# A change to a kernel

A Trainium2 kernel in raw Bass. Each change is traced through the code before it is run; then its result is given, and at the end why.

## The inputs

From the reference program:

~~~python
D_MODEL = 1024
BATCH = 1
SEQ = 256
DEPTH = 2
CHUNK = 64
CONV_CH = 512
CONV_WIDTH = 3
GLA_HEADS = 4
GLA_DK = 64
GLA_DV = 128
GLA_KW = GLA_HEADS * GLA_DK
GLA_VW = GLA_HEADS * GLA_DV
GATE_RANK = 16
GATE_NORMALIZER = 16.0
GATE_LOG_MIN = -1.0
MIX_WIDTH = CONV_CH + GLA_VW
IN_WIDTH = 3 * CONV_CH + 2 * GLA_KW + 2 * GLA_VW + GATE_RANK
IN_SPLITS = (
    CONV_CH,
    2 * CONV_CH,
    3 * CONV_CH,
    3 * CONV_CH + GLA_KW,
    3 * CONV_CH + 2 * GLA_KW,
    3 * CONV_CH + 2 * GLA_KW + GLA_VW,
    3 * CONV_CH + 2 * GLA_KW + 2 * GLA_VW,
)
D_FF = 2816
N_EXPERTS = 8
TOP_K = 2
D_FF_EXPERT = 2816
N_DENSE = (DEPTH + 1) // 2
N_MOE = DEPTH // 2
DEEPNORM_ALPHA = (2.0 * DEPTH) ** 0.25
DEEPNORM_BETA = (8.0 * DEPTH) ** -0.25
LN_EPS = 1e-5
RMS_EPS = 1e-6
N_A = DEPTH // 2
N_B = DEPTH - N_A
PLE_DIM = 256
FOX_HEADS = 16
FOX_HEAD_DIM = D_MODEL // FOX_HEADS
FOX_IN = 3 * D_MODEL + FOX_HEADS
FOX_GATE_BIAS = 3.0
MLA_HEADS = 16
QK_NOPE_DIM = 128
BLOCK_Q = 128
def setup_inputs(seed=0):
    out = dict(first_inputs(seed))
    for name, value in second_inputs(seed + 1).items():
        if name != "x":
            out[name + "_2"] = value
    return out
def setup_inputs(seed=0):
    import zlib
    import numpy as np
    out = dict(_drawn_inputs(seed))
    spreads = {}
    factors = {'gk_b': 8.0,
     'gla_norm_w': 5.828,
     'ple_b_gate_2': 8.0,
     'fox_b_f_2': 44.576,
     'mla_q_norm_2': 8.0,
     'kv_norm_2': 8.0}
    for name, (base, spread) in spreads.items():
        noise = np.random.default_rng([zlib.crc32(name.encode()), seed]).standard_normal(out[name].shape)
        drawn = base * np.exp(spread * noise) if base else spread * noise
        out[name] = __import__('jax').numpy.asarray(drawn.astype(out[name].dtype))
    for name, factor in factors.items():
        out[name] = (out[name] * factor).astype(out[name].dtype)
    return out
~~~

## The kernel

This version passes the check below. Parts that the changes do not touch are left out, as marked.

~~~python
from contextlib import ExitStack
from functools import partial
import numpy as np
import concourse.bass as bass
from concourse import mybir
F32 = mybir.dt.float32
F32R = mybir.dt.float32r
U32 = mybir.dt.uint32
ALU = mybir.AluOpType
ACT = mybir.ActivationFunctionType
AX = mybir.AxisListType
P = 128
S = 256
T = S // P
D = 1024
KD = D // P
# ... lines 17 to 23 left out
KW = HEADS * DK
VW = HEADS * DV
RANK = 16
# ... lines 27 to 40 left out
FOX_D = 64
# ... lines 42 to 44 left out
VH = 128
# ... lines 46 to 49 left out
RW = 2
# ... lines 51 to 55 left out
WCOLS = 512
# ... lines 57 to 80 left out
ADA_ROWS = 24
# ... lines 82 to 121 left out
    half = ROPE // 2
# ... lines 123 to 128 left out
class Tally:
    DELTA = {
# ... lines 131 to 136 stand in the diff
        "out2": dict(w=4, acc=2, lo=16, lin=12),
        "ln": dict(dve=2, pool=2, free=1, src=2, ln=1),
        "trs8": dict(tg=4, act=4),
        "ffn": dict(g=2 * NU, tg=NU + 1, w=NU, d=NU, act=3 * NU + 1, lo=6 * NU),
        "moe": dict(lo=PAIR * PAIRS),
# ... lines 142 to 151 left out
    def after(self, kind):
# ... lines 153 to 158 left out
        new.free, new.src = self.free + e.get("free", 0), self.src + e.get("src", 0)
        new.ln, new.lo = self.ln + e.get("ln", 0), self.lo + e.get("lo", 0)
        new.lin = self.lin + e.get("lin", 0)
        return new
# ... lines 163 to 169 stand in the diff
        plan += [("ada", l + 1)] if l + 1 < DEPTH else []
    for i in range(DEPTH):
        if i:
            plan += [("tr8", "x"), ("kvdown", 0)]
        plan += [("trs8", "x"), ("ffn", ("ffn1", i)), ("ln", ("half", 0))]
        plan += [("kvturn", 0), ("tr8", "x"), ("mla", 0), ("out2", ("mla", 0))] if i else \
                [("trs8", "x"), ("fox", 0), ("out1", ("fox", 0))]
# ... lines 177 to 183 stand in the diff
    plan = stages()
    tallies = [Tally()]
    for kind, _ in plan:
        tallies.append(tallies[-1].after(kind))
    steps = [(kind, arg, t, plan[max(i - 1, 0)][0]) for i, ((kind, arg), t) in enumerate(zip(plan, tallies))]
# ... lines 189 to 197 left out
    tied = {woven(i): i for i in range(len(plan)) if woven(i)}
# ... lines 199 to 202 left out
    def split_early(i):
        kind, _, n, _ = steps[i + 1]
        if kind in ("gla", "fox", "out1", "out2", "ple", "ffn"):
            return kind, n
        return None, None
    with ExitStack() as ctx:
        def sb(name, cols, dt=F32, rows=P):
            return ctx.enter_context(nc.sbuf_tensor(name, [rows, cols], dt))
        def sem(name):
            return ctx.enter_context(nc.semaphore(name))
        G = ctx.enter_context(nc.psum_tensor("G", [P, 2, 512], F32))
        TB = ctx.enter_context(nc.psum_tensor("TB", [P, 2, 512], F32))
        A = ctx.enter_context(nc.psum_tensor("A", [P, 4, 512], F32))
# ... lines 216 to 225 left out
        small = sb("small", 296)
# ... lines 227 to 233 left out
        BIG = 2 * 4096
# ... lines 235 to 237 left out
        def split_tensor(name, cols, at):
            return nc.alloc_sbuf_tensor_at(name, [P, cols], F32R, offset=at)
        uh = split_tensor("u_hi", KD * S, arena_at)
        ul = split_tensor("u_lo", KD * S, arena_at + 4 * 2048)
# ... lines 242 to 261 left out
        ada_rows = sb("ada_rows", 512)
# ... lines 263 to 268 left out
        ident, ones = C("ident"), C("ones")
        def area(at, *shape):
            size = 1
            for s in shape:
                size *= s
            v = arena[:, at:at + size]
            if len(shape) == 2:
                v = v.rearrange("p (a b) -> p a b", a=shape[0])
            if len(shape) == 3:
                v = v.rearrange("p (a b c) -> p a b c", a=shape[0], b=shape[1])
            return v
        uT = area(0, 16, S)
        src = area(4096, T, D)
# ... lines 282 to 290 left out
        mod = area(BIG, 6, D)
# ... lines 292 to 294 left out
        glowT = area(BIG + 13984, S)
        gkw2 = area(BIG + 14240, KW)
        gkb = area(BIG + 14496, KW)
        low_raw = area(BIG + 14752, KD * RANK)
        low_hi = split_tensor("gla_low_hi", KD * RANK, arena_at + 4 * (BIG + 14880))
        low_lo = split_tensor("gla_low_lo", KD * RANK, arena_at + 4 * (BIG + 15008))
# ... lines 301 to 342 left out
        ssq = small[:, 44:52].rearrange("p (t h) -> p t h", t=T)
        dec = small[:, 52:60].rearrange("p (t a c) -> p t a c", t=T, a=2)
        condT = small[:, 60:68]
        one = small[0:1, 68:69]
        c_row = hbuf[0:1, :]
# ... lines 348 to 353 stand in the diff
        top8 = small[:, 160:176].rearrange("p (t e) -> p t e", t=T)
        gap = small[:, 176:178]
        fullest = small[:, 272:273]
        e2 = small[:, 178:180]
        w1 = small[:, 180:182]
# ... lines 359 to 371 left out
        acc_free = sem("acc_free")
# ... lines 373 to 376 left out
        src_ready = sem("src_ready")
# ... lines 378 to 381 left out
        down_full = [sem(f"down_full{i}") for i in range(RD)]
        s_con = sem("con_loaded")
# ... lines 384 to 391 stand in the diff
        c_turned = sem("c_turned")
        one_ready = sem("one_ready")
        dq_done = sem("mla_queries_down")
        dq_read = sem("mla_queries_down_read")
        s_gla = sem("gla_params_loaded")
# ... lines 397 to 400 left out
        gla_low_T = sem("gla_low_read")
# ... lines 402 to 478 left out
        lin_used = sem("lin_used")
# ... lines 480 to 487 stand in the diff
            if isinstance(c, int) and c == 0:
# ... lines 489 to 536 left out
        def flat(ap):
            return {2: lambda a: a, 3: lambda a: a.rearrange("p a b -> p (a b)")}[len(ap.shape)](ap)
# ... lines 539 to 546 left out
        def _(sp):
# ... lines 548 to 556 left out
            def fill(view_k, kt, cols, freed_by):
                w = state_w["w"]
                dst = wide[w % RW][:, 0:kt * cols].rearrange("p (k c) -> p k c", k=kt)
# ... lines 560 to 592 left out
            def mixer_half(l, c, half, n):
# ... lines 594 to 597 left out
                rows = slice(4 * half, 4 * half + 4)
# ... lines 599 to 610 left out
            for index, (kind, arg, n, _) in enumerate(steps):
# ... lines 612 to 660 left out
                elif kind == "moe":
                    gates, ups, dns = I["moe_w_gate"][0], I["moe_w_up"][0], I["moe_w_down"][0]
                    sp.wait_ge(ada_used, ADA_ROWS * DEPTH)
                    def load_piece(p, at):
                        what, e, u, q = PIECES[at]
                        dst, full, j, ring = raw_piece(n, at)
# ... lines 667 to 669 left out
                        if what == "down":
                            row = u * WCOLS + q * P
# ... lines 672 to 717 left out
        def _(pe):
# ... lines 719 to 729 left out
            def mm(o, lhsT, rhs, start, stop):
                return nc.tensor.matmul(o, lhsT, rhs, start=start, stop=stop, skip_group_check=True)
            def tok(t):
                return slice(t * P, (t + 1) * P)
# ... lines 734 to 787 left out
            uhv = uh[:, :].rearrange("p (k s) -> p k s", k=KD)
            ulv = ul[:, :].rearrange("p (k s) -> p k s", k=KD)
            hthv = hth[:, :].rearrange("p (f s) -> p f s", f=2)
            htlv = htl[:, :].rearrange("p (f s) -> p f s", f=2)
            def mm3(o, a_hi, a_lo, b_hi, b_lo, start, stop):
                mm(o, a_hi, b_hi, start, False)
                mm(o, a_hi, b_lo, False, False)
                return mm(o, a_lo, b_hi, False, stop)
# ... lines 796 to 803 left out
            def linear(n, chunks, act_hi, act_lo, kpp, open_chunk, out_of, done, per_bank, turned=(), second_half=None, between=None):
                for c in range(chunks):
                    for q in range(4):
                        pe.wait_ge(lo_ready, n.lo + 4 * c + q + 1)
                        if q == 0:
                            open_chunk(c)
                        hi = l_hi[q % 2][:, :].rearrange("p (k c) -> p k c", k=kpp)
                        lo = l_lo[q % 2][:, :].rearrange("p (k c) -> p k c", k=kpp)
                        if second_half and c == 0 and q < 2:
                            head_products(n, q, second_half, act_hi, act_lo, out_of)
                            continue
                        for kk in range(kpp):
                            k = kpp * q + kk
                            for b in range(2):
                                o = out_of(c, b)
                                start, stop = k == 0, k == 4 * kpp - 1
                                if c in turned:
                                    for f in range(2):
                                        at = slice((2 * b + f) * P, (2 * b + f + 1) * P)
                                        last = mm3(o[:, f * S:(f + 1) * S], hi[:, kk, at], lo[:, kk, at],
                                                   act_hi[:, k, :], act_lo[:, k, :], start and f == 0, stop)
                                else:
                                    last = mm3(o, act_hi[:, k, tok(b)], act_lo[:, k, tok(b)], hi[:, kk, :], lo[:, kk, :],
                                               start, stop)
                                if stop and (per_bank or b):
                                    last.then_inc(done, 1)
                        if q < 3:
                            last.then_inc(lin_used, 1)
                        if between:
                            between(c, q)
# ... lines 834 to 1047 left out
            def run_packed(n):
                def up_piece(p, kind, e, u, q, bank):
                    at = PIECE_AT[kind, e, u, q]
                    pe.wait_ge(lo_ready, n.lo + p * PAIR + at + 1)
                    for kk in range(2):
                        k = 2 * q + kk
                        row = e * 1024 + k * P
# ... lines 1055 to 1183 left out
            def run_all(n, i):
# ... lines 1185 to 1194 left out
                def down_product(e, u):
# ... lines 1196 to 1198 left out
                    for q in range(unit_chunks(u)):
                        at = PIECE_AT["down", e, u, q]
                        pe.wait_ge(lo_ready, i * PAIR + (n.lo + at + 1))
                        for t in range(T):
                            for half in range(2):
                                cols = slice(half * 512, half * 512 + 512)
                                rows = slice(q * S + t * P, q * S + t * P + P)
# ... lines 1206 to 1232 left out
            def ada_product(row, k, bank):
                for j in range(4):
                    last = mm(bank[32 * j:32 * j + 32, :], condT[:, k:k + 1].to_broadcast([P, 32]),
                              row[:, j * 512:(j + 1) * 512], k == 0, k == KD - 1)
                last.then_inc(ada_used, 1)
# ... lines 1238 to 1250 stand in the diff
                wr = wide[w % RW][:, :].rearrange("p (k h d) -> p k h d", k=2, h=8)
                g = n.g + 12 * c
# ... lines 1253 to 1258 left out
            for index, (kind, arg, n, before) in enumerate(steps):
                if kind == "ada":
                    pe.wait_ge(g_read, n.g) if n.g else None
                    if arg == 0:
                        pe.wait_ge(s_c, 16)
                        pe.wait_ge(one_ready, 1)
                        for k in range(KD):
                            last = mm(TB[:, 0, k:k + 1], c_row[:, tok(k)], one, True, True)
# ... lines 1267 to 1272 stand in the diff
                            pe.wait_ge((wide_full, wide_full2)[h % 2][w % RW], NEED_WIDE * (w // RW + 1))
# ... lines 1274 to 1281 stand in the diff
                        kv_up(n, 0)
                    fill = CLOCK_FILL.get(index, (0, 0, 0))
                    pe.wait_ge(g_read, n.g)
                    for t in range(T):
                        keep_clock(fill[t], G[:, 1, :])
                        pe.wait_ge(src_ready, n.src - T + t + 1)
                        for j in range(2):
                            transposes(n.tg + 2 * t + j, [x[:, t, tok(4 * j + k)] for k in range(4)])
                elif kind == "trs8":
# ... lines 1291 to 1296 left out
                    if before == "gla":
                        layer = plan[index - 1][1]
                        pe.wait_ge(g_read, n.g - 2)
                        keep_clock(fill[0], TB[:, (n.tg + 1) % 2, :])
                        for t in range(T):
                            pe.wait_ge(gla_y, T * layer + t + 1)
                            transposes(n.tg + t, [src[:, t, tok(4 + k)] for k in range(4)])
                        for t in range(T):
                            pe.wait_ge(g_read, n.g - 1 + t)
                            transposes(n.tg + T + t, [src[:, t, tok(k)] for k in range(4)])
                        pe.wait_ge(gla_conv_read, T * (layer + 1))
                        pe.wait_ge(ada_rows_ready, 3 * layer + 3)
# ... lines 1309 to 1319 stand in the diff
                        if ple[0] == "ple":
                            pe.wait_ge(s_ple, 48 * (ple[1] + 1))
                            for k in range(2):
                                for t in range(T):
                                    last = nc.tensor.transpose(G[:, 1, tok(2 * k + t)], ptok[:, t, tok(k)], ident)
# ... lines 1325 to 1329 left out
                    for t in range(T):
                        keep_clock(fill[t], spare)
                        pe.wait_ge(src_ready, n.src if t else first)
                        for j in range(groups):
                            transposes(n.tg + groups * t + j, [view[:, t, tok(4 * j + k)] for k in range(4)])
                    keep_clock(fill[2], spare)
                elif kind == "gla":
                    pe.wait_ge(t_evac, n.tg)
# ... lines 1338 to 1349 stand in the diff
                            mm(o, ones[0:1, :], gkb[0:1, :], True, False)
                            last = mm(o, glowT[0:RANK, tok(t)], gkw2[0:RANK, :], False, True)
# ... lines 1352 to 1594 left out
        def _(act):
# ... lines 1596 to 1598 left out
            def link(ins):
                step[0] += 1
                ins.then_inc(act_step, 1)
                act.wait_ge(act_step, step[0])
# ... lines 1603 to 1615 left out
            def attention(n, m, tg0, max0, fox):
                banks = bank_filled(FOX_D if fox else VH)
                for i in range(GROUPS + 5):
# ... lines 1619 to 1629 left out
                    for at, (j, t, b) in enumerate(banks):
                        if j == i - 4:
                            hi, _, bank = heads_halves(fox, t, b)
                            act.wait_ge(acc_done, n.acc + at + 1)
                            nc.scalar.activation(hi, bank, ACT.Copy).then_inc(heads_hi, 1)
                    if i in (GROUPS - 4, GROUPS - 2):
                        linear(m, (int(i == GROUPS - 2),))
            def linear(n, pieces, done=None, done_of=None, ring=(l_hi[0][:, :], l_hi[1][:, :]), slots=range(6)):
                for p in pieces:
                    c, q = divmod(p, 4)
                    w = n.w + slots[c]
                    if q % 2 == 0:
                        half = wide_full2 if q else wide_full
                        act.wait_ge(half[w % RW], NEED_WIDE * (w // RW + 1))
                    depth = len(ring)
                    if p >= depth:
                        last_c, last_q = divmod(p - depth, 4)
                        if last_q == 3:
                            act.wait_ge(done, done_of(last_c))
                        else:
# ... lines 1650 to 1660 stand in the diff
                        w = n.w + j
                        act.wait_ge(wide_full[w % RW], ring_count((c - j) + past, w, RW, NEED_WIDE))
# ... lines 1663 to 1682 left out
                    nc.scalar.activation(to[:, :], raw, ACT.Copy).then_inc(hi_ready, 1)
                return piece
            def run_packed(n, next_piece):
                def round_piece(p, at):
# ... lines 1687 to 1689 left out
                    nc.scalar.activation(w_hi[at % RING][:, :], raw, ACT.Copy).then_inc(hi_ready, 1)
# ... lines 1691 to 1695 left out
                def turned(p, e, u):
# ... lines 1697 to 1756 left out
            def run_all(n, i):
# ... lines 1758 to 1776 left out
                def turned(e, u):
# ... lines 1778 to 1789 left out
            def run_dense(n, tail):
# ... lines 1791 to 1794 left out
                def turned(j, c):
# ... lines 1796 to 1832 left out
            def read_bank(g, dst, cols):
                act.wait_ge(g_done, g + 1)
                nc.scalar.activation(flat(dst), G[:, g % 2, 0:cols], ACT.Copy).then_inc(g_read, 1)
# ... lines 1836 to 1843 left out
            for index, (kind, arg, n, before) in enumerate(steps):
                if kind == "start":
# ... lines 1846 to 1854 stand in the diff
                        if before != "kvdown" and plan[index - 2][0] != "moe":
                            for q in range(4):
# ... lines 1857 to 1859 left out
                    if next_kind == "ple":
                        act.wait_ge(ple_turned, plan[index + 1][1] + 1)
                        nc.scalar.activation(flat(pT), G[:, 1, :], ACT.Copy).then_inc(ple_turned_read, 1)
                    groups = 2
                    dst = uh[:, :].rearrange("p (k s) -> p k s", k=4 * groups)
# ... lines 1865 to 1870 left out
                elif kind in ("out1", "out2"):
                    chunks = 2 if kind == "out1" else 4
                    for p in range(2, 4 * chunks):
# ... lines 1874 to 1881 left out
                        nc.scalar.activation(out_tiles(c == chunks - 1, q)[0][:, :],
                                             wide[w % RW][:, q * 1024:(q + 1) * 1024], ACT.Copy).then_inc(hi_ready, 1)
# ... lines 1884 to 1892 left out
                elif kind == "gla":
                    def log_terms():
# ... lines 1895 to 1898 left out
                        nc.scalar.activation(terms, terms, ACT.Ln, bias=1.0).then_inc(gla_log, 1)
                    def exponentials(t):
# ... lines 1901 to 1903 left out
                        nc.scalar.activation(e3[:, t, 2 * KW:3 * KW], bank[:, 0:KW], ACT.Exp, scale=-1.0).then_inc(gla_exp, 1)
                    def squares(t):
                        act.wait_ge(gla_out, T * arg + t + 1)
                        for h in range(HEADS):
                            last = nc.scalar.activation(hT[:, t * VW + h * DV:t * VW + (h + 1) * DV], A[:, 1 - t, h * DV:(h + 1) * DV], ACT.Square,
# ... lines 1909 to 1915 stand in the diff
                            log_terms()
                        if p == 4:
                            act.wait_ge(gla_dec, arg + 1)
                            nc.scalar.activation(small[:, 52:60], A[:, 0, 0:8], ACT.Exp).then_inc(gla_dec_ready, 1)
# ... lines 1920 to 1922 left out
                        if p == 9:
                            for bank, dst in enumerate((gqT, gkT)):
                                act.wait_ge(gla_turned, 2 * arg + bank + 1)
                                nc.scalar.activation(flat(dst), A[:, bank, :], ACT.Copy).then_inc(gla_turns, 1)
# ... lines 1927 to 1935 left out
                    if arg == 0:
                        act.wait_ge(s_rout, 16)
                        nc.scalar.activation(rout_hi[:, :], routw[:, :], ACT.Copy).then_inc(rout_hi_ready, 1)
# ... lines 1939 to 2009 left out
        def _(pool):
            def bc(row):
                return row.partition_broadcast(P)
            def load_ln(s):
                if s < 2 * DEPTH:
                    name = ("ln1", "ln2")[s % 2]
                    rows = I[f"{name}_g"][s // 2], I[f"{name}_b"][s // 2]
                elif s < 6 * DEPTH:
                    i, j = divmod(s - 2 * DEPTH, 4)
                    rows = I["ln_g_2"][i, j], I["ln_b_2"][i, j]
                else:
                    return
                for half, row in enumerate(rows):
                    pool.dma_start(lnp[:, half * D:(half + 1) * D], bc(row)).then_inc(s_ln, 16)
# ... lines 2024 to 2039 stand in the diff
                pool.dma_start(kept.rearrange("(j c) -> j c", j=4), ada_rows[0:P:32, :]).then_inc(rows_out, 16)
                pool.wait_ge(rows_out, 16 * (2 * l + group))
                for half in range(2):
                    pool.dma_start(mod[:, 2 * group + half, :], bc(kept[half * D:(half + 1) * D])).then_inc(rows_in, 16)
            def load_ple(i):
                pool.dma_start(bgate, bc(I["ple_b_gate_2"][i])).then_inc(s_ple, 16)
                pool.dma_start(ple_proj, I["ple_w_proj_2"][i].rearrange("(k p) c -> p k c", p=P)).then_inc(s_ple, 16)
                pool.dma_start(ptok, I["p_2"][i, 0].rearrange("(t p) c -> p t c", p=P)).then_inc(s_ple, 16)
# ... lines 2048 to 2054 left out
            def link(ins):
                steps_done[0] += 1
                ins.then_inc(pool_step, 1)
                pool.wait_ge(pool_step, steps_done[0])
            def fold(layer, n):
                pool.wait_ge(s_ln, 32 * (n.ln + 1))
                pool.wait_ge(rows_in, 32 * (2 * layer + 2))
                V = nc.gpsimd
                link(V.tensor_scalar(mod[:, 4, :], mod[:, 4, :], 1.0, None, ALU.add))
                link(V.tensor_tensor(mod[:, 0, :], lnp[:, D:2 * D], mod[:, 4, :], ALU.mult))
                link(V.tensor_tensor(mod[:, 3, :], mod[:, 3, :], mod[:, 0, :], ALU.add))
                V.tensor_tensor(mod[:, 4, :], mod[:, 4, :], lnp[:, 0:D], ALU.mult).then_inc(norm_folded, 1)
# ... lines 2067 to 2075 stand in the diff
            load_ln(0)
            pool.dma_start(routw[:, :].rearrange("p (k e) -> p k e", k=KD),
                           I["router_w"][0].rearrange("(k p) e -> p k e", p=P)).then_inc(s_rout, 16)
            pool.wait_ge(s_con, 16)
            for index, (kind, arg, n, _) in enumerate(steps):
# ... lines 2081 to 2086 left out
                elif kind == "ln":
# ... lines 2088 to 2091 left out
                    pool.wait_ge(src_ready, n.src + (4 if folded else 2))
                    if folded:
# ... lines 2094 to 2102 stand in the diff
                    if n.ln == 2 * DEPTH - 1:
                        pool.dma_start(qnw, bc(I["mla_q_norm_2"][0])).then_inc(s_attn, 16)
                        pool.dma_start(kvnw, bc(I["kv_norm_2"])).then_inc(s_attn, 16)
                        pool.dma_start(bfrow[0:1, :], I["fox_b_f_2"]).then_inc(s_attn, 16)
# ... lines 2107 to 2112 left out
        def _(dve):
            V = nc.vector
            step = [0]
            def link(ins):
                step[0] += 1
                ins.then_inc(dve_step, 1)
                dve.wait_ge(dve_step, step[0])
            def copy_out(g, dst, cols, scale=None):
                dve.wait_ge(g_done, g + 1)
                if scale is None:
                    V.tensor_copy(flat(dst), G[:, g % 2, 0:cols]).then_inc(g_read, 1)
                else:
                    V.tensor_scalar(dst, G[:, g % 2, 0:cols], scale, None, ALU.mult).then_inc(g_read, 1)
            def log_sigmoid(g, scratch, cols, a):
                dve.wait_ge(act_ready, a)
                V.scalar_tensor_tensor(out=scratch, in0=G[:, g % 2, 0:cols], scalar=0.0, in1=scratch,
                                       op0=ALU.min, op1=ALU.subtract).then_inc(g_read, 1)
                dve.wait_ge(g_read, g + 1)
            def mean_eps(t, width, size, a):
                dve.wait_ge(act_ready, a)
                V.tensor_scalar(ve[:, t, 0:width], ssq[:, t, 0:width], 1.0 / size, RMS_EPS,
                                ALU.mult, ALU.add).then_inc(dve_ready, 1)
# ... lines 2135 to 2142 left out
            def attention(n, m, g0, tg0, max0, act0, fox):
                banks = bank_filled(FOX_D if fox else VH)
                mask = con[:, CONST_COLS["open"][0]:CONST_COLS["causal"][1]]
                for i in range(GROUPS + 5):
                    if i < GROUPS:
# ... lines 2148 to 2155 left out
                        if fox:
                            V.tensor_tensor(part, bank, shut, ALU.add).then_inc(g_read, 1)
                        else:
                            V.scalar_tensor_tensor(out=part, in0=bank, scalar=float((NOPE + ROPE) ** -0.5), in1=shut,
                                                   op0=ALU.mult, op1=ALU.add).then_inc(g_read, 1)
# ... lines 2161 to 2169 left out
                    for at, (j, t, b) in enumerate(banks):
                        if j == i - 4:
                            hi, lo, bank = heads_halves(fox, t, b)
                            dve.wait_ge(heads_hi, (0 if fox else 4) + at + 1)
                            V.tensor_tensor(lo, bank, hi.bitcast(F32), ALU.subtract).then_inc(acc_free, 1)
                dve.wait_ge(acc_free, n.free + len(banks))
# ... lines 2176 to 2184 left out
            def linear_rest(n, c, q, slots=range(6)):
                at = q % 2
# ... lines 2187 to 2206 stand in the diff
                    for q in range(4):
                        if c < chunks and (c or q >= 2):
                            linear_rest(n, c, q, slots)
                        if q == 1 and c and evac:
                            for b in range(2):
                                dve.wait_ge(g_done, n.g + 2 * (c - 1) + b + 1)
                                evac(c - 1, b).then_inc(g_read, 1)
                        if between:
                            between(c, q)
            def resters(n, units, past, by_tile=False):
                def piece(j, c, q):
# ... lines 2218 to 2227 left out
                    V.tensor_tensor(w_lo[to][:, :], raw, w_hi[to][:, :].bitcast(F32), ALU.subtract).then_inc(lo_ready, 1)
# ... lines 2229 to 2256 left out
            def run_packed(n, next_rest, norm):
                def rest(p, at):
                    dve.wait_ge(hi_ready, n.lo + p * PAIR + at + 1)
                    V.tensor_tensor(w_lo[at % RING][:, :], raw_piece(n, at)[0], w_hi[at % RING][:, :].bitcast(F32),
                                    ALU.subtract).then_inc(lo_ready, 1)
# ... lines 2262 to 2266 left out
                def turned(p, e, u):
# ... lines 2268 to 2272 left out
                def add(p, e, t, bank):
# ... lines 2274 to 2359 left out
            def run_all(n, i):
                def rest(at):
                    dve.wait_ge(hi_ready, i * PAIR + (n.lo + at + 1))
                    V.tensor_tensor(w_lo[at % RING][:, :], raw_piece(n, at)[0], w_hi[at % RING][:, :].bitcast(F32),
                                    ALU.subtract).then_inc(lo_ready, 1)
# ... lines 2365 to 2371 left out
                def turned(e, u):
# ... lines 2373 to 2401 left out
            def run_dense(n, tail, after_first, dense):
# ... lines 2403 to 2406 left out
                def turned(j, c):
# ... lines 2408 to 2453 left out
            def early_rest(index, q):
                kind, m = split_early(index)
                if kind == "ffn":
                    for k in (2 * q, 2 * q + 1):
                        resters(m, NU, 0, True)(0, 0, k)
                elif kind:
                    linear_rest(m, 0, q)
            def lower_half(kind, n, i, groups, before=None):
                hi, lo = (v[:, :].rearrange("p (k s) -> p k s", k=4 * groups) for v in (uh, ul))
                t, j = turn_order(i, groups, before)
                at = (slice(None), slice(4 * j, 4 * j + 4), slice(t * P, (t + 1) * P))
# ... lines 2465 to 2474 stand in the diff
                                            op0=ALU.subtract, op1=ALU.mult))
                dve.wait_ge(pool_ready, n.pool + t + 1)
                V.scalar_tensor_tensor(out=src[:, t, :], in0=src[:, t, :], scalar=rstd[:, t, 0:1], in1=mod[:, row, :],
                                       op0=ALU.mult, op1=ALU.add).then_inc(src_ready, 2)
# ... lines 2479 to 2503 left out
            def moments(arg, t):
# ... lines 2505 to 2508 left out
                V.tensor_scalar(ve[:, t, 0:1], mv[:, t, 1:2], (4.0 if arg[0] == "half" else 1.0) * LN_EPS, None,
                                ALU.add).then_inc(dve_ready, 1)
# ... lines 2511 to 2517 left out
            def woven_norm(index, arg, n, before, add=None):
                behind = woven(index)
                trs = steps[behind][2]
                row = plan[index + 1][1] if behind == index + 2 else None
                by_tile = before in ("out1", "out2")
# ... lines 2523 to 2547 left out
                V.tensor_copy(nmax[0:1, 0:1], mv[0:1, 0, 0:1]).then_inc(acc_free, 1)
# ... lines 2549 to 2558 left out
                dve.wait_ge(src_ready, n.src + 2 * step)
# ... lines 2560 to 2574 left out
                V.tensor_copy(nmax[0:1, 0:1], rstd[0:1, 0, 0:1]).then_inc(dve_ready, 1)
            for index, (kind, arg, n, before) in enumerate(steps):
# ... lines 2577 to 2593 stand in the diff
                        terms = lsg.rearrange("p t c -> p (t c)")
                        link(V.scalar_tensor_tensor(out=terms, in0=A[:, 1, :], scalar=0.0, in1=terms,
                                                    op0=ALU.min, op1=ALU.subtract))
# ... lines 2597 to 2650 left out
                    def between(c, q):
# ... lines 2652 to 2671 left out
                            dve.wait_ge(gla_state, 2 * arg + 1)
                            states(2).then_inc(gla_state, 1)
# ... lines 2674 to 2680 stand in the diff
                        if p == 19:
                            conv_terms(0, 2)
# ... lines 2683 to 2694 left out
                    def read_out(c, b):
                        at = GLA_CHUNKS[c]
                        dst = proj[:, b, at * 512:(at + 1) * 512]
# ... lines 2698 to 2887 left out
~~~

## The check

Each version is built for the chip and then run in the instruction-level simulator with its race detector on. The run must end, and the outputs must be finite and agree with the reference within bounds. A version can fail by a data race, a semaphore race, a deadlock, NaN or inf, wrong values, a read of memory that it has not written, or a refusal by the build. The simulator fills memory that was never written with NaN and refuses most reads of bytes that still belong to an earlier tile.

## Change 1, to the kernel above

~~~diff
--- before.py
+++ after.py
@@ -131,6 +131,8 @@
         "start": dict(),
         "ada": dict(w=2),
         "mod": dict(src=2),
+        "turned": dict(),
+        "modT": dict(),
         "tr8": dict(tg=4),
         "gla": dict(g=12, w=6, dve=2, pool=2, lo=24, lin=18),
         "out1": dict(w=2, acc=2, lo=8, lin=4),
@@ -163,7 +165,7 @@
 def stages():
     plan = [("start", 0), ("ada", 0)]
     for l in range(DEPTH):
-        plan += [("mod", 0), ("trs8", "src"), ("gla", l), ("trs8", "src"), ("out1", ("w_out", l)),
+        plan += [("turned", l), ("modT", l), ("gla", l), ("trs8", "src"), ("out1", ("w_out", l)),
                  ("ln", ("mod", 2)), ("mod", 3), ("trs8", "src")]
         plan += [("ffn", "dense")] if l % 2 == 0 else [("router", 0), ("moe", 0)]
         plan += [("ln", ("mod", 5))]
@@ -177,7 +179,7 @@
         plan += [("ln", ("plain", 0)), ("trs8", "x"), ("ffn", ("ffn2", i)), ("ln", ("half", 0)),
                  ("trs8", "x"), ("ple", i), ("ln", ("gate", 0))]
     return plan
-CLOCK_FILL = {3: (2, 0, 0), 5: (3, 0, 2), 9: (3, 2, 0), 14: (2, 0, 0), 16: (3, 0, 2), 20: (2, 9, 0), 24: (3, 0, 0),
+CLOCK_FILL = {5: (3, 0, 2), 9: (3, 2, 0), 16: (3, 0, 2), 20: (2, 9, 0), 24: (3, 0, 0),
               27: (4, 6, 0), 31: (4, 0, 0), 34: (4, 0, 0), 37: (4, 5, 0), 39: (0, 0, 1), 47: (3, 0, 2),
               50: (4, 0, 0)}
 def build(nc, I, out):
@@ -348,6 +350,7 @@
         nmax = small[:, 76:78]
         rsum = small[:, 80:112].rearrange("p (t h) -> p t h", t=T)
         rinv = small[:, 112:144].rearrange("p (t h) -> p t h", t=T)
+        mod_cols = small[:, 276:292].rearrange("p (g b) -> p g b", g=4)
         logit = small[:, 144:160].rearrange("p (t e) -> p t e", t=T)
         gate_T = hbuf[0:FOX_H, 0:S]
         logit_T = hbuf[0:EXPERTS, 0:S]
@@ -384,8 +387,8 @@
         s_x = sem("x_loaded")
         s_c = sem("c_loaded")
         s_rout = sem("router_loaded")
-        s_ada = [sem(f"ada_bias{row}_loaded") for row in range(2)]
-        s_bias = [sem(f"ada_bias_group{group}_loaded") for group in (1, 2)]
+        s_bias = [sem(f"ada_bias_group{group}_loaded") for group in range(3)]
+        s_gk = sem("gate_params_loaded")
         rows_out = sem("ada_rows_kept")
         rows_in = sem("ada_rows_spread")
         mini_full = [sem(f"ada_rows_loaded{i}") for i in range(RD)]
@@ -480,8 +483,12 @@
         cond_ready = sem("cond_ready")
         ada_used = sem("ada_used")
         ada_rows_ready = sem("ada_rows_ready")
-        ada_spread = sem("ada_spread")
-        ada_read = sem("ada_read")
+        ada_turned = sem("ada_rows_turned")
+        ada_cols = sem("ada_columns_ready")
+        x_turned = sem("x_turned")
+        mod_done = sem("modulated_whole")
+        mod_high = sem("modulated_high")
+        mod_low = sem("modulated_low")
         def ring_count(base, n, depth, need):
             return base * (need // depth) + need * (n // depth + 1)
         def up_pieces(c, j):
@@ -1238,13 +1245,17 @@
             def ada_mini(l, i, k, bank):
                 pe.wait_ge(mini_full[i % RD], 16 * ada_loads(l, i))
                 ada_product(down[i % RD][:, :], k, bank)
-            def ada_spread_rows(layer, banks):
+            def turn_x(layer, t, ready):
+                if layer:
+                    pe.wait_ge(src_ready, ready)
+                for k in range(KD):
+                    last = nc.tensor.transpose(A[:, 2 * t + k // 4, tok(k % 4)], x[:, t, tok(k)], ident)
+                last.then_inc(x_turned, 1)
+            def turn_ada_rows(layer):
                 pe.wait_ge(ada_rows_ready, 3 * layer + 1)
-                for j in range(4):
-                    if layer or j >= 2:
-                        pe.wait_ge(ada_read, 4 * layer + j - 1)
-                    mm(banks[j % len(banks)], ones[32 * j:32 * j + 1, :], ada_rows[32 * j:32 * j + 1, :], True, True) \
-                        .then_inc(ada_spread, 1)
+                for b in range(4):
+                    last = nc.tensor.transpose(G[:, 1, tok(b)], ada_rows[:, tok(b)], ident)
+                last.then_inc(ada_turned, 1)
             def kv_up(n, c):
                 w = n.w + 2 * c
                 wide_ready(w)
@@ -1267,6 +1278,11 @@
                         last.then_inc(c_turned, 1)
                         pe.wait_ge(cond_ready, 1)
                     for k in range(KD):
+                        if k == KD - 2 and arg == 0:
+                            pe.wait_ge(s_con, 16)
+                            pe.wait_ge(s_x, 16)
+                        if k >= KD - 2:
+                            turn_x(arg, k - KD + 2, n.src - 1 + k - KD + 2)
                         if k in GROUP_0_WIDE:
                             h = GROUP_0_WIDE.index(k)
                             w = n.w + h // 2
@@ -1274,8 +1290,7 @@
                             ada_product(wide[w % RW][:, h % 2 * ADA_COLS:(h % 2 + 1) * ADA_COLS], k, G[:, 0, :])
                         else:
                             ada_mini(arg, GROUP_0_DOWN.index(k), k, G[:, 0, :])
-                    pe.wait_ge(s_con, 16)
-                    ada_spread_rows(arg, (G[:, 1, :], G[:, 0, :]))
+                    turn_ada_rows(arg)
                 elif kind == "tr8":
                     if plan[index + 1][0] == "mla":
                         pe.wait_ge(t_evac, n.tg)
@@ -1309,11 +1324,7 @@
                         keep_clock(fill[2], G[:, 1, :])
                         continue
                     spare = G[:, 1, :]
-                    if plan[index + 1][0] == "gla":
-                        spare = A[:, 3, :]
-                        if n.free:
-                            pe.wait_ge(acc_free, n.free)
-                    elif n.g:
+                    if n.g:
                         pe.wait_ge(g_read, n.g)
                     if late_half(index):
                         ple = plan[index + 1]
@@ -1338,12 +1349,14 @@
                     def low_product():
                         pe.wait_ge(gla_low_lo, arg + 1)
                         for k in range(KD):
+                            if k % 2 == 0:
+                                pe.wait_ge(mod_low, 4 * arg + k // 2 + 1)
                             cols = slice(k * RANK, (k + 1) * RANK)
-                            last = mm3(A[0:RANK, 0, 0:S], low_hi[:, cols], low_lo[:, cols], uhv[:, k, :], ulv[:, k, :],
+                            last = mm3(G[0:RANK, 0, 0:S], low_hi[:, cols], low_lo[:, cols], uhv[:, k, :], ulv[:, k, :],
                                        k == 0, k == KD - 1)
                         last.then_inc(gla_low, 1)
                     def logits():
-                        pe.wait_ge(s_gla, 64 * (arg + 1))
+                        pe.wait_ge(s_gk, 32 * (arg + 1))
                         pe.wait_ge(gla_low_T, arg + 1)
                         for t in range(T):
                             o = A[:, 1, t * KW:(t + 1) * KW]
@@ -1650,11 +1663,6 @@
                             act.wait_ge(lin_used, n.lin + 3 * last_c + last_q + 1)
                     nc.scalar.activation(ring[p % depth], wide[w % RW][:, q * 1024:(q + 1) * 1024], ACT.Copy) \
                         .then_inc(hi_ready, 1)
-            def gather_rows(layer, bank):
-                act.wait_ge(ada_used, ADA_ROWS * layer + KD)
-                if layer:
-                    act.wait_ge(rows_out, 32 * layer)
-                nc.scalar.activation(ada_rows[:, :], bank, ACT.Copy).then_inc(ada_rows_ready, 1)
             def rounder(n, past, third_free, by_tile=False):
                 def piece(j, c, q):
                     if q < 4:
@@ -1846,9 +1854,14 @@
                     act.wait_ge(c_turned, 1)
                     nc.scalar.activation(condT, TB[:, 0, 0:KD], ACT.Silu).then_inc(cond_ready, 1)
                 elif kind == "ada":
-                    gather_rows(arg, G[:, 0, :])
                     act.wait_ge(s_low, 16 * (arg + 1))
                     nc.scalar.activation(low_hi[:, :], low_raw, ACT.Copy).then_inc(gla_low_hi, 1)
+                elif kind == "modT":
+                    for i in range(4):
+                        act.wait_ge(mod_done, KD * arg + 2 * i + 2)
+                        nc.scalar.activation(uh[:, 2 * i * S:(2 * i + 2) * S], flat(area(4096, KD, S)[:, 2 * i:2 * i + 2, :]),
+                                             ACT.Copy).then_inc(mod_high, 1)
+                    linear(split_early(index)[1], range(2))
                 elif kind == "trs8":
                     next_kind, m = split_early(index)
                     if next_kind == "ffn":
@@ -1909,7 +1922,7 @@
                                                         accum_out=ssq[:, t, h:h + 1])
                         last.then_inc(gla_squares, 1)
                     act.wait_ge(gla_low, arg + 1)
-                    nc.scalar.activation(glowT[0:RANK, :], A[0:RANK, 0, 0:S], ACT.Copy).then_inc(gla_low_T, 1)
+                    nc.scalar.activation(glowT[0:RANK, :], G[0:RANK, 0, 0:S], ACT.Copy).then_inc(gla_low_T, 1)
                     for p in range(2, 24):
                         linear(n, (p,), g_done, lambda c: n.g + 2 * c + 2)
                         if p == 2:
@@ -2024,16 +2037,14 @@
             def load_gla(l):
                 pool.dma_start(convw, bc(I["conv_w"][l])).then_inc(s_gla, 16)
                 pool.dma_start(gnw, bc(I["gla_norm_w"][l])).then_inc(s_gla, 16)
-                pool.dma_start(gkw2[0:RANK, :], I["gk_w2"][l]).then_inc(s_gla, 16)
-                pool.dma_start(gkb[0:1, :], I["gk_b"][l:l + 1]).then_inc(s_gla, 16)
-            def load_ada(l, rows):
-                for row in rows:
-                    pool.dma_start(mod[:, row, :], bc(I["ada_b"][l, row * D:(row + 1) * D])).then_inc(s_ada[row], 16)
+            def load_gk(l):
+                pool.dma_start(gkw2[0:RANK, :], I["gk_w2"][l]).then_inc(s_gk, 16)
+                pool.dma_start(gkb[0:1, :], I["gk_b"][l:l + 1]).then_inc(s_gk, 16)
             def load_bias(l, group):
                 for j in range(4):
                     at = group * ADA_COLS + j * 512
                     pool.dma_start(mod[32 * j:32 * j + 32, 2 * group, 0:512],
-                                   I["ada_b"][l, at:at + 512].partition_broadcast(32)).then_inc(s_bias[group - 1], 16)
+                                   I["ada_b"][l, at:at + 512].partition_broadcast(32)).then_inc(s_bias[group], 16)
             def spread_rows(l, group):
                 pool.wait_ge(ada_rows_ready, 3 * l + group + 1)
                 kept = ada_kept[2 * l + group - 1]
@@ -2067,9 +2078,10 @@
             def load_low(l):
                 pool.dma_start(low_raw.rearrange("p (k r) -> p k r", k=KD),
                                I["w_in"][l].rearrange("(k p) c -> p k c", p=P)[:, :, C_LOW:C_LOW + RANK]).then_inc(s_low, 16)
-            load_ada(0, (0, 1))
+            load_bias(0, 0)
             load_low(0)
-            pool.wait_ge(ada_used, 4)
+            load_gk(0)
+            pool.wait_ge(ada_used, KD)
             for group in (1, 2):
                 load_bias(0, group)
             load_gla(0)
@@ -2094,9 +2106,10 @@
                         pool.wait_ge(x_ready, T * (n.ln // 2 + 1))
                     load_ln(n.ln + 1)
                     if n.ln == 0:
-                        load_ada(1, (0, 1))
+                        load_bias(1, 0)
                     if n.ln == 1:
                         load_low(1)
+                        load_gk(1)
                         load_gla(1)
                         for group in (1, 2):
                             load_bias(1, group)
@@ -2187,20 +2200,13 @@
                 dve.wait_ge(hi_ready, n.lo + 4 * c + q + 1)
                 V.tensor_tensor(l_lo[at][:, :], wide[(n.w + slots[c]) % RW][:, q * 1024:(q + 1) * 1024],
                                 l_hi[at][:, :].bitcast(F32), ALU.subtract).then_inc(lo_ready, 1)
-            def add_rows(l, banks):
-                for j in range(4):
-                    row, half = j // 2, j % 2
-                    dst = mod[:, row, half * 512:(half + 1) * 512]
-                    dve.wait_ge(s_ada[row], 16 * (l + 1))
-                    dve.wait_ge(ada_spread, 4 * l + j + 1)
-                    V.tensor_tensor(dst, banks[j % len(banks)], dst, ALU.add).then_inc(ada_read, 1)
             def sum_rows(l, group, bank):
                 dve.wait_ge(ada_used, ADA_ROWS * l + KD * (group + 1))
-                dve.wait_ge(s_bias[group - 1], 64 * (l + 1))
+                dve.wait_ge(s_bias[group], 64 * (l + 1))
                 if group == 1:
-                    dve.wait_ge(ada_spread, 4 * (l + 1))
-                else:
-                    dve.wait_ge(rows_out, 16 * (2 * l + 1))
+                    dve.wait_ge(ada_turned, l + 1)
+                elif group or l:
+                    dve.wait_ge(rows_out, 16 * (2 * l + (1 if group else 0)))
                 V.tensor_tensor(ada_rows[:, :], bank, mod[:, 2 * group, 0:512], ALU.add).then_inc(ada_rows_ready, 1)
             def linear(n, chunks, evac, slots=range(6), between=None):
                 for c in range(chunks + 1):
@@ -2465,10 +2471,31 @@
                 dve.wait_ge(act_ready, n.act + i + 1)
                 V.tensor_tensor(lo[at], TB[:, (n.tg + i) % 2, :].rearrange("p (k s) -> p k s", k=4),
                                 hi[at].bitcast(F32), ALU.subtract).then_inc(t_evac, 1)
-            def modulate(t, row):
-                link(V.scalar_tensor_tensor(out=src[:, t, :], in0=mod[:, row + 1, :], scalar=1.0, in1=x[:, t, :],
-                                            op0=ALU.add, op1=ALU.mult))
-                V.tensor_tensor(src[:, t, :], src[:, t, :], mod[:, row, :], ALU.add).then_inc(src_ready, 1)
+            def modulate_turned(l):
+                dve.wait_ge(ada_turned, l + 1)
+                rows = G[:, 1, :].rearrange("p (b g r) -> p g b r", b=4, g=4)[:, :, :, 0]
+                V.tensor_copy(mod_cols[:, 0:2], rows[:, 0:2])
+                V.tensor_scalar(mod_cols[:, 2:4], rows[:, 2:4], 1.0, None, ALU.add).then_inc(ada_cols, 1)
+                dve.wait_ge(ada_cols, l + 1)
+                dve.wait_ge(x_turned, T * (l + 1))
+                whole = area(4096, KD, S)
+                def times_plus(k):
+                    V.tensor_scalar(whole[:, k, :].rearrange("p (t s) -> p t s", t=T),
+                                    A[:, k // 4:4:2, k % 4 * P:(k % 4 + 1) * P],
+                                    mod_cols[:, 2 + k // 4, k % 4:k % 4 + 1], mod_cols[:, k // 4, k % 4:k % 4 + 1],
+                                    ALU.mult, ALU.add).then_inc(mod_done, 1)
+                def rest(i):
+                    dve.wait_ge(mod_done, KD * l + 2 * i + 2)
+                    dve.wait_ge(mod_high, 4 * l + i + 1)
+                    at = slice(2 * i * S, (2 * i + 2) * S)
+                    V.tensor_tensor(ul[:, at], flat(whole[:, 2 * i:2 * i + 2, :]), uh[:, at].bitcast(F32), ALU.subtract) \
+                        .then_inc(mod_low, 1)
+                for i in range(4):
+                    times_plus(2 * i)
+                    times_plus(2 * i + 1)
+                    if i:
+                        rest(i - 1)
+                rest(3)
             def folded(n, t, row):
                 dve.wait_ge(norm_folded, n.ln // 2 + 1)
                 link(V.scalar_tensor_tensor(out=src[:, t, :], in0=x[:, t, :], scalar=mv[:, t, 0:1], in1=mod[:, row + 1, :],
@@ -2577,17 +2604,16 @@
                 if kind == "start":
                     V.memset(one, 1.0).then_inc(one_ready, 1)
                 elif kind == "ada":
-                    add_rows(arg, (G[:, 1, :], G[:, 0, :]))
-                    dve.wait_ge(ada_read, 4 * (arg + 1))
                     dve.wait_ge(gla_low_hi, arg + 1)
                     V.tensor_tensor(low_lo[:, :], low_raw, low_hi[:, :].bitcast(F32), ALU.subtract).then_inc(gla_low_lo, 1)
+                    sum_rows(arg, 0, G[:, 0, :])
                     if arg == 0:
                         dve.wait_ge(s_con, 16)
                         dve.wait_ge(s_x, 16)
-                elif kind == "mod":
-                    if index + 1 not in tied:
-                        for t in range(T):
-                            modulate(t, arg)
+                elif kind == "modT":
+                    modulate_turned(arg)
+                    early_rest(index, 0)
+                    early_rest(index, 1)
                 elif kind == "gla":
                     def gates():
                         dve.wait_ge(gla_log, arg + 1)
@@ -2674,7 +2700,7 @@
                         if p == 14:
                             sum_rows(arg, 1, A[:, 2, :])
                         if p == 18:
-                            dve.wait_ge(s_gla, 64 * (arg + 1))
+                            dve.wait_ge(s_gla, 32 * (arg + 1))
                             conv_terms(0, 0)
                             conv_terms(0, 1)
                             mean_square(0)
~~~

### Trace

1. Hunks in order.
- `Tally`: adds `turned` and `modT`, both empty.
- `stages`: `("mod", 0), ("trs8", "src")` become `("turned", l), ("modT", l)`, two entries for two.
- `CLOCK_FILL` loses 3 and 14.
- `mod_cols`: `small[:, 276:292]`.
- Semaphores: `s_bias` has three entries; `s_gk`, `ada_turned`, `ada_cols`, `x_turned`, `mod_done`, `mod_high` and `mod_low` are new; `s_ada`, `ada_spread` and `ada_read` go.
- PE: `turn_x` (A banks 0-3), `turn_ada_rows` (G bank 1), `low_product` moved from A bank 0 to G bank 0 with `mod_low` waits, `logits` on `s_gk`.
- ACT: `gather_rows` removed, `modT` added, `glowT` read from G bank 0.
- Pool: `load_gk`, group 0 of `load_bias`, start wait `KD`.
- DVE: `sum_rows` for group 0, `modulate_turned`, `s_gla` at 32 per layer.

2. Indices and tallies. Layer 0 is start 0, ada 1, turned 2, modT 3, gla 4, trs8 5, out1 6, ln 7, mod 8, trs8 9, ffn 10, ln 11, ada 12. Layer 1 has turned 13, modT 14, gla 15. The dropped fill keys 3 and 14 are exactly the removed turns. The old pair gave src 2, tg 4, act 4; no instruction of the new pair increments `src_ready`, `t_evac`, `act_ready` or the turn counters, so zero is right. TB parity `(n.tg + i) % 2` moves by 4 and is unchanged. DVE no longer handles `mod`; the remaining `mod` entries at 8 and 19 precede the turns that the folded norm serves. `tied` itself is partly in left-out lines.

3. `mod_cols` needs columns 276 to 291 of 296. The nearest printed name is `fullest` at 272. Left-out names could only be checked there. DVE writes all 16 columns before reading any: two instructions, the second increments `ada_cols`, and `dve.wait_ge(ada_cols, l + 1)` follows. Does the first instruction, without an increment, count as finished? The Trainium skill's PSUM page calls VectorE's queue strict FIFO, but its VectorE page warns that program order alone is no read-after-write guarantee. Here the wait on the later instruction's completion intervenes; the skill's one-intervening-op observation also fits, so the first write is covered.

4. Group 0 sum. PE fills `G[:, 0, :]` with four 32-row products per k, all 128 partitions. `load_bias(l, 0)` makes four DMAs of 16 into `s_bias[0]`, each 32 partitions of `mod[:, 0, 0:512]`; the wait is 64 * (l + 1). For l = 0 no `rows_out` wait is needed, as `ada_rows` has no earlier use. For l = 1 it waits 32, both earlier spreads. Group 1 waits `ada_turned` l + 1, so the PE read of `ada_rows` is over; group 2 waits 16 * (2l + 1). `ada_rows_ready` gains 3 per layer, all now from DVE, and PE waits 3l + 1. `load_bias(1, 0)` overwrites `mod` row 0 only after the linked `fold`. Closed.

5. Column mapping. `transpose(G[:, 1, tok(b)], ada_rows[:, tok(b)], ident)` leaves channel 128b + p of row 32g at column 128b + 32g. The view `(b g r)` with r = 32, index 0, picks that. Overall channel is 512g + 128b + p: shift is g 0 and 1, scale g 2 and 3. For k = 5: shift `mod_cols[:, 1, 1]`, scale `mod_cols[:, 3, 1]`, channel 640 + p. Right; 1.0 is added to the scale only.

6. Turning x. t = 0 fills A banks 0 and 1, t = 1 banks 2 and 3. `A[:, k // 4:4:2, ...]` takes k // 4 and k // 4 + 2, which are t = 0 and t = 1. `tensor_scalar` has one PSUM input, two fp32 pointer scalars of one dtype and an SBUF output, which is legal. Layer 0 waits `s_con` and `s_x` at k = 6. Could ACT need ada progress before loading x? ACT's start is left out; no printed line shows such a cycle. Layer 1 waits `n.src - 1` and `n.src`, the two increments of the norm at 11; this agrees with the existing `src_ready, n.src - T + t + 1`.

7. uh and ul. `times_plus` increments `mod_done` eight times a layer; ACT waits 2, 4, 6, 8 (plus 8 in layer 1) and writes two k blocks each time. DVE's `rest(i)` waits the same count and `mod_high` 4l + i + 1. First trip: blocks 0 and 1, then 2 and 3, then `rest(0)`; last, `rest(3)` after 8. No cycle, since ACT waits only for earlier DVE work. Old PE readers of uh in layer 1 precede `x_turned` on PE, and DVE waits for that before `mod_done` releases ACT. `whole` covers exactly the 2048 columns of `src`.

8. Early pieces. `split_early(3)` looks at step 4, `gla`. ACT makes pieces 0 and 1, DVE's two `early_rest` calls wait `n.lo + 1` and `n.lo + 2`. The loop in `gla` resumes at p = 2. Counts match, and the old turn had the same role.

9. Low product. At k = 0, 2, 4, 6 PE waits `mod_low` 4 * arg + 1 to + 4. The last wait implies all A reads and the G bank 1 read by `mod_cols` are over, so `logits` may write A bank 1 and later products G bank 1. G bank 0 was read by `sum_rows` before `ada_rows_ready`, awaited by PE. Start on k = 0 overwrites what the bank held where the product lands.

10. Does the gla linear overwrite G bank 0 while ACT copies `glowT` from it? `logits` contains `pe.wait_ge(gla_low_T, arg + 1)`. If `logits` is called before the first linear product, PE is held and the bank is free; if it is called between pieces, the first product may collide. The calls and `open_chunk` are in left-out lines. The same lines decide whether the linear's reads of uh stand behind `low_product`'s waits. Printed facts: ACT copies `glowT` before p = 2, and `s_gk` is requested ahead of the pool wait, which fits early logits, but neither settles the order. The question stays open, with no printed line showing the collision.

11. Gate and conv loads. `load_gk` gives 32 a layer, `logits` waits 32 * (arg + 1); `load_gla` now gives 32 and the p == 18 wait asks 32. Layer 1 loads both at `n.ln == 1`. Pool's `ada_used, KD` is met by PE's eight products, which need only `s_bias`-free work, so no cycle. ACT's `ada` keeps only `s_low` and `low_hi`; `gla_low_hi` still precedes DVE's `low_lo`.

12. Weighing. Counts, mapping, legality and reuse close in the printed lines. The riskiest new access is the G bank 0 low product and its ACT read; it is closed by `pe.wait_ge(gla_low_T, arg + 1)` provided that `logits` precedes the linear. The forecast is a pass, with a race on that bank as the main alternative.

Verdict before the run: it passes the check (chance of passing: 66 in 100).

### Result

The version passed the check. It also gave the right result on a Trainium2 chip.

## Why change 1 passed

A near version failed with a data race:

~~~text
PsumBankConflict: PSUM bank conflict (core 0): DVE READ(A) and the earlier Activation READ(A) both use PSUM bank 4, partitions 0-31, and nothing orders them: the earlier instruction is Activation instruction #8 and engine DVE is only synchronized with Activation instructions through #4.
Prior Instruction I-14742 : ACT Activation out=[dt.float32r@u_hi_49_set+768:[[2048, 128], [1, 256]]] in=[dt.float32@A_set+384:[[2048, 128], [1024, 2], [1, 128]], dt.float32@small_set+279:[[296, 128], [1, 1]], dt.float32@small_set+287:[[296, 128], [1, 1]], 0] func=ActivationFunctionType.Identity  update:S[modulated_high]++1
[cut]
~~~

From that version to this one:

~~~diff
--- before.py
+++ after.py
@@ -1858,11 +1858,8 @@
                     nc.scalar.activation(low_hi[:, :], low_raw, ACT.Copy).then_inc(gla_low_hi, 1)
                 elif kind == "modT":
-                    act.wait_ge(x_turned, T * (arg + 1))
-                    act.wait_ge(ada_cols, arg + 1)
-                    for k in range(KD):
-                        nc.scalar.activation(uh[:, k * S:(k + 1) * S].rearrange("p (t s) -> p t s", t=T),
-                                             A[:, k // 4:4:2, k % 4 * P:(k % 4 + 1) * P], ACT.Identity,
-                                             bias=mod_cols[:, k // 4, k % 4:k % 4 + 1],
-                                             scale=mod_cols[:, 2 + k // 4, k % 4:k % 4 + 1]).then_inc(mod_high, 1)
+                    for i in range(4):
+                        act.wait_ge(mod_done, KD * arg + 2 * i + 2)
+                        nc.scalar.activation(uh[:, 2 * i * S:(2 * i + 2) * S], flat(area(4096, KD, S)[:, 2 * i:2 * i + 2, :]),
+                                             ACT.Copy).then_inc(mod_high, 1)
                     linear(split_early(index)[1], range(2))
                 elif kind == "trs8":
@@ -2490,5 +2487,5 @@
                 def rest(i):
                     dve.wait_ge(mod_done, KD * l + 2 * i + 2)
-                    dve.wait_ge(mod_high, KD * l + 2 * i + 2)
+                    dve.wait_ge(mod_high, 4 * l + i + 1)
                     at = slice(2 * i * S, (2 * i + 2) * S)
                     V.tensor_tensor(ul[:, at], flat(whole[:, 2 * i:2 * i + 2, :]), uh[:, at].bitcast(F32), ALU.subtract) \
~~~

The place most likely to break is A, which the turned x fills. `times_plus` has DVE read `A[:, k // 4:4:2, ...]`, so blocks 0 to 3 use A's first and third banks. No ACT instruction may touch those banks while these reads run.

In the near version, ACT's `modT` branch read the same A slices after `x_turned` and `ada_cols`, just as DVE did, with nothing between the two. The message names ACT's read at `A_set+384`, writing `u_hi` at +768. That is block 3, in PSUM bank 4 (G has 0 and 1, TB 2 and 3, A 4 to 7). The DVE partner is likely a `times_plus` of blocks 0 to 3. DVE's first wait on `mod_high`, in `rest(0)`, comes only after those four.

Here ACT waits `act.wait_ge(mod_done, KD * arg + 2 * i + 2)` and copies from `area(4096, KD, S)`, which is SBUF, so in the `modT` step DVE alone reads A. `rest` waits the matching `4 * l + i + 1`. The rule is in the message and in the Trainium skill's PSUM page: two engines on one bank and quadrant collide, two reads included.

The trace in hindsight. The forecast was right. Step 7 decided it: it traced ACT's waits 2, 4, 6, 8 on `mod_done`, but it never asked whether ACT and DVE share a bank of A, which is the near version's fault. 

Step 10's doubt about G bank 0 rested on left-out calls of `logits` and `open_chunk`; the simulator and chip runs report no failure there. Step 6's question about ACT's x load is settled by the run ending. Step 11's "no cycle" omits PE's `s_con` and `s_x` waits at k = 6, whose loaders are in left-out lines. Step 4's "only after the linked `fold`" also rests on a call site left out. The trace named no definite second fault.

To carry over. When a change splits work on one PSUM tile between ScalarE and VectorE, check each bank and quadrant for reads by both engines that no semaphore orders; reading an SBUF copy behind the writer's semaphore removes that conflict.
